# A change to a kernel

A Trainium2 kernel in Tile for eight cores. Each change is traced through the code before it is run; then its result is given, and at the end why.

## The inputs

From the reference program:

~~~python
D_MODEL = 1024
BATCH = 1
SEQ = 512
DEPTH = 2
N_META = 16
EXPAND = 2
D_INNER = EXPAND * D_MODEL
N_A = DEPTH // 2
N_B = DEPTH - N_A
GLA_HEADS = 4
GLA_DK_TOTAL = D_INNER // 2
GLA_HEAD_K = GLA_DK_TOTAL // GLA_HEADS
GLA_HEAD_V = D_INNER // GLA_HEADS
GLA_GATE_RANK = 16
GLA_GATE_NORMALIZER = 16.0
GLA_CHUNK = 16
GLA_IN_COLS = 2 * GLA_DK_TOTAL + D_INNER + GLA_GATE_RANK + D_INNER
FOX_HEADS = 16
FOX_HEAD_DIM = D_INNER // FOX_HEADS
FOX_BLOCK = 128
FOX_IN_COLS = 2 * D_INNER
KV_COLS = 2 * D_INNER + FOX_HEADS
RMS_EPS = 1e-6
NEG_INF = -1e30
kernel_name = "gla_fox_yoco_meta_hybrid"
_drawn_inputs = setup_float32
def setup_float32(seed: int = 0) -> dict:
    key = jax.random.key(0)
    ks = jax.random.split(key, 16)
    f32 = jnp.float32
    nrm = lambda k, shape, scale: jax.random.normal(k, shape, f32) * scale
    return {
        "x": nrm(ks[0], (BATCH, SEQ, D_MODEL), 1.0),
        "meta_tokens": nrm(ks[1], (N_META, D_MODEL), 1.0),
        "norm_g": 1.0 + nrm(ks[2], (DEPTH, D_MODEL), 0.02),
        "gla_w_in": nrm(ks[3], (N_A, D_MODEL, GLA_IN_COLS), D_MODEL ** -0.5),
        "gla_w_gate_up": nrm(ks[4], (N_A, GLA_GATE_RANK, GLA_DK_TOTAL), GLA_GATE_RANK ** -0.5),
        "gla_b_gate": nrm(ks[5], (N_A, GLA_DK_TOTAL), 0.02),
        "gla_head_norm_g": 1.0 + nrm(ks[6], (N_A, GLA_HEAD_V), 0.02),
        "gla_w_out": nrm(ks[7], (N_A, D_INNER, D_MODEL), 0.5 * D_INNER ** -0.5),
        "kv_norm_g": 1.0 + nrm(ks[8], (D_MODEL,), 0.02),
        "fox_w_kv": nrm(ks[9], (D_MODEL, KV_COLS), D_MODEL ** -0.5),
        "fox_b_forget": nrm(ks[10], (FOX_HEADS,), 0.02),
        "fox_w_in": nrm(ks[11], (N_B, D_MODEL, FOX_IN_COLS), D_MODEL ** -0.5),
        "fox_w_out": nrm(ks[12], (N_B, D_INNER, D_MODEL), 0.5 * D_INNER ** -0.5),
        "final_norm_g": 1.0 + nrm(ks[13], (D_MODEL,), 0.02),
    }
def setup_float32(seed=0):
    import zlib
    import numpy as np
    out = dict(_drawn_inputs(seed))
    spreads = {}
    factors = {'norm_g': 4.274,
     'gla_b_gate': 8.0,
     'gla_head_norm_g': 8.0,
     'kv_norm_g': 8.0,
     'fox_b_forget': 8.0,
     'final_norm_g': 2.746}
    for name, (base, spread) in spreads.items():
        noise = np.random.default_rng([zlib.crc32(name.encode()), seed]).standard_normal(out[name].shape)
        drawn = base * np.exp(spread * noise) if base else spread * noise
        out[name] = __import__('jax').numpy.asarray(drawn.astype(out[name].dtype))
    for name, factor in factors.items():
        out[name] = (out[name] * factor).astype(out[name].dtype)
    return out
def setup_inputs():
    return {k: jnp.asarray(v).astype(jnp.bfloat16) for k, v in setup_float32(0).items()}
~~~

## The kernel

This version passes the check below. Parts that the changes do not touch are left out, as marked.

~~~python
from contextlib import ExitStack
import numpy as np
import ml_dtypes
import concourse.bass as bass
import concourse.tile as tile
from concourse import mybir
ACT = mybir.ActivationFunctionType
ALU = mybir.AluOpType
BF = mybir.dt.bfloat16
F16 = mybir.dt.float16
F32 = mybir.dt.float32
U16 = mybir.dt.uint16
L = 528
HALF = 264
N = 88
M = 11
EPS = 1e-6
ALL8 = ("core_a", "core_b", "hbm")
HEAD4 = ("core_a", "core_b")
def input_shard_spec():
    return {
        "gla_w_gate_up": (None, None, HEAD4),
        "gla_b_gate": (None, HEAD4),
        "gla_w_out": (None, HEAD4, None),
        "fox_b_forget": (ALL8,),
        "fox_w_out": (None, ALL8, None),
    }
QI, QD, QL32, QL64 = 0, N, 2 * N, 2 * N + 32
KD, KL64, KL32 = 2 * N + 56, 3 * N + 56, 3 * N + 120
ETOT = 3 * N + 152
# ... lines 31 to 47 left out
def _pack(parts, dt):
    off, cols, o = {}, [], 0
    for k, v in parts.items():
        off[k] = (o, v.shape[1])
        o += v.shape[1]
        cols.append(v)
    return off, np.concatenate(cols, 1).astype(dt)
def _consts16():
    te, trem = _tables()
    a = np.arange(N)
    tri = (np.arange(128)[:, None] <= a[None, :]).astype(np.float64)
    return _pack({"te": te, "trem": trem, "id": np.eye(128), "tri": tri}, np.float16)
def _constsbf():
    neg = np.where(np.arange(N)[None, :] > np.arange(128)[:, None], 1e30, 0.0)
    return np.concatenate([np.eye(128), neg], 1).astype(ml_dtypes.bfloat16)
def _half_table():
    t = np.zeros((2, 128, N + 1))
    a = np.arange(N)
    t[1, a, a] = 1.0
    t[0, a[16:], a[16:]] = 1.0
    t[0, N + np.arange(16), np.arange(16)] = 1.0
    t[1, :, N] = 1.0
    return t.reshape(256, N + 1).astype(np.float16)
def _own_table():
    t = np.zeros((8, 128, 2 * M))
    m = np.arange(M)
    for c in range(8):
        t[c, c * M + m, m] = 1.0
        t[c, N + m, M + m] = 1.0
    return t.reshape(1024, 2 * M).astype(ml_dtypes.bfloat16)
def _sel_table():
    t = np.zeros((128, 2 * N))
    p = np.arange(N)
    t[8 + p % 8, p] = 1.0
    t[p[:, None], N + p[None, :]] = p[:, None] // 8 == p[None, :] // 8
    return t.astype(ml_dtypes.bfloat16)
class Plan:
    HOP = 0.17
    def __init__(self, arrivals, resources, fill):
        self.fill = fill
        self.window = 0.25
        self.lean = {"ACT": 0.0, "DVE": 0.0, "POOL": 0.0}
        self.free = {}
        self.time = dict(arrivals)
        self.res = {k: [0.0] * n for k, n in resources.items()}
        self.chains = []
    def add(self, gen, prio, after=0.0):
        self.chains.append([list(prio), gen, after, None, next(gen), (after, None)])
    def start(self, chain):
        engs, durs, deps, acq, rel, sig = chain[4]
        low = 0.0
        base, on = chain[5] if "^" in deps else chain[2:4]
        for d in deps:
            if d == "^":
                continue
            if d.lstrip("?") not in self.time:
                return None
            if d[0] == "?":
                continue
            low = max(low, self.time[d] + self.HOP)
        need = {}
        for a in acq:
            need[a] = need.get(a, 0) + 1
        for a, n in need.items():
            if len(self.res[a]) < n:
                return None
            low = max(low, sorted(self.res[a])[n - 1] + self.HOP)
        best = None
        for eng, dur in zip(engs, durs):
            t = base + (self.HOP if on not in (None, eng) else 0.03 if eng == "PE" else 0.12)
            t = max(t, self.free.get(eng, 0.0), low)
            cost = t + dur + (self.lean[eng] if len(engs) > 1 else 0.0)
            if best is None or cost < best[0]:
                best = (cost, t, eng, dur)
        return best[1:]
    def run(self):
        while self.chains:
            cand = [(self.start(c), i) for i, c in enumerate(self.chains)]
            cand = [(x, i) for x, i in cand if x is not None]
            assert cand, [c[4] for c in self.chains]
            first = min(x[0] for x, i in cand)
            (t, eng, dur), i = min(((x, i) for x, i in cand if x[0] <= first + self.window),
                                   key=lambda x: (self.chains[x[1]][0][0], x[0][0]))
            c = self.chains[i]
            engs, durs, deps, acq, rel, sig = c[4]
            if eng == "PE":
                self.fill(t - self.free.get(eng, 0.0))
            end = t + dur
            self.free[eng] = end
            for a in acq:
                self.res[a].sort()
                self.res[a].pop(0)
            for a in rel:
                a, _, lag = a.partition("@")
                self.res[a].append(end + float(lag or 0))
            for a in sig:
                a, _, lag = a.partition("@")
                self.time[a] = end + float(lag or 0)
            if "^" not in deps:
                c[5] = (c[2], c[3])
            if "^" not in deps or end >= c[2]:
                c[2], c[3] = end, eng
            if len(c[0]) > 1:
                c[0].pop(0)
            try:
                c[4] = c[1].send(eng)
            except StopIteration:
                self.chains.pop(i)
def step(eng, dur, deps="", acq="", rel="", sig=""):
    durs = dur if isinstance(dur, tuple) else (dur,)
    return eng.split("/"), durs, deps.split(), acq.split(), rel.split(), sig.split()
ORDER = []
AFTER = []
SLACK = (0.25, 0.0)
def pe(cols):
    return cols / 1950.0
def kernel(tc, ins, outs):
    nc = tc.nc
    out = outs[0]
    V, S, T, G = nc.vector, nc.scalar, nc.tensor, nc.gpsimd
    S.preload_act_table_set("natural_log_exp_and_others")
    o16, c16 = _consts16()
    d16 = nc.inline_tensor(c16, name="c16")
    dbf = nc.inline_tensor(_constsbf(), name="cbf")
    dhalf = nc.inline_tensor(_half_table(), name="chalf")
    dsel = nc.inline_tensor(_sel_table(), name="csel")
    down = nc.inline_tensor(_own_table(), name="cown")
    with ExitStack() as ctx:
        P = ctx.enter_context(tc.sbuf_pool(name="persist", bufs=1))
        W = ctx.enter_context(tc.sbuf_pool(name="work", bufs=2))
        PS = ctx.enter_context(tc.psum_pool(name="ps", bufs=1))
        def bank(shape, dt=F32):
            return PS.tile(shape, dt, tag="mm", name="mm", bufs=7)
        cid = nc.sync.partition_id()
        head = cid // 2
        half = cid % 2
        xin = ins["x"]
        def q_sync(dst, src):
            nc.sync.dma_start(out=dst, in_=src)
        def wload(dst, src):
            nc.sync.dma_start(out=dst, in_=src.rearrange("(k p) c -> p k c", p=128))
        xt = [P.tile([N + 16, 1024], BF, name="x0"), P.tile([N, 1024], BF, name="x1"), P.tile([N, 1024], BF, name="x2")]
        S.dma_start(out=xt[0][N:N + 16, :], in_=ins["meta_tokens"][:, :])
        q_sync(xt[0][16:N, :], xin[0, bass.ds(half * 264, 72), :])
        q_sync(xt[0][0:16, :], xin[0, bass.ds(half * 248, 16), :])
        gw = ins["gla_w_in"]
        wk = P.tile([128, 8, 256], BF, name="wk", tag="wk")
        wq = P.tile([128, 8, 256], BF, name="wq", tag="wq")
        wv = P.tile([128, 8, 512], BF, name="wv", tag="wv")
        wr = P.tile([128, 8, 512], BF, name="wr", tag="wr")
        wg = P.tile([128, 8, 16], BF, name="wg")
        rows1 = P.tile([16, 128], BF, name="rows1")
        rows = P.tile([20, 128], BF, name="rows")
        kbf = P.tile([128, 128 + N], BF, name="kbf")
        hsel = P.tile([128, N + 1], F16, name="hsel")
        k16 = P.tile([128, c16.shape[1]], F16, name="k16")
        wup = P.tile([17, 256], BF, name="wup")
        S.dma_start(out=rows1[:], in_=ins["norm_g"][:, :].flatten().rearrange("(k p) -> k p", p=128))
        S.dma_start(out=wup[0:16, :], in_=ins["gla_w_gate_up"][0, :, :])
        S.dma_start(out=wg[:], in_=gw[0, :, 4096:4112].rearrange("(k p) c -> p k c", p=128))
        G.dma_start(out=kbf[:], in_=dbf[:, :])
        G.dma_start(out=wup[16:17, :], in_=ins["gla_b_gate"][:, :])
        q_sync(hsel[:], dhalf[bass.ds(half * 128, 128), :])
        q_sync(xt[1][:], xin[0, bass.ds(half * 264 + 72, N), :])
        wload(wk[:], gw[0, :, bass.ds(head * 256 + 1024, 256)])
        q_sync(xt[2][:], xin[0, bass.ds(half * 264 + 160, N), :])
        wload(wv[:, :, 0:256], gw[0, :, bass.ds(head * 512 + 2048, 256)])
        q_sync(k16[:], d16[:, :])
        wload(wv[:, :, 256:512], gw[0, :, bass.ds(head * 512 + 2304, 256)])
        G.dma_start(out=rows[0:8, :], in_=ins["kv_norm_g"][:].rearrange("(k p) -> k p", p=128))
        G.dma_start(out=rows[8:16, :], in_=ins["final_norm_g"][:].rearrange("(k p) -> k p", p=128))
        G.dma_start(out=rows[16:20, :], in_=ins["gla_head_norm_g"][:, :].flatten().rearrange("(k p) -> k p", p=128))
        wload(wq[:], gw[0, :, bass.ds(head * 256, 256)])
        wload(wr[:, 0:4], gw[0, 0:512, bass.ds(head * 512 + 4112, 512)])
        wload(wr[:, 4:8], gw[0, 512:1024, bass.ds(head * 512 + 4112, 512)])
        voff = cid * 256
        kvw, fw = ins["fox_w_kv"], ins["fox_w_in"]
        w2 = dict((nm, P.tile([128, 8, 256], BF, name="w2" + nm)) for nm in "kq")
        wload(w2["k"][:], kvw[:, bass.ds(voff, 256)])
        wload(w2["q"][:], fw[0, :, bass.ds(voff, 256)])
        w2["v"] = P.tile([128, 8, 258], BF, name="w2v")
        bf_row = P.tile([1, 2], BF, name="bf_row")
        q_sync(bf_row[:], ins["fox_b_forget"][:].rearrange("(o c) -> o c", o=1))
        wo1 = P.tile([128, 4, 1024], BF, name="wo1")
        nc.sync.dma_start(out=wo1[:], in_=ins["gla_w_out"][0, :, :].rearrange("(k p) c -> p k c", p=128))
        wload(w2["v"][:, :, 0:256], kvw[:, bass.ds(voff + 2048, 256)])
        with nc.allow_non_contiguous_dma(reason="two forget columns"):
            wload(w2["v"][:, :, 256:258], kvw[:, bass.ds(cid * 2 + 4096, 2)])
        xo = []
        osel = P.tile([128, 2 * M], BF, name="osel")
        ksel = P.tile([N, 2 * N], BF, name="ksel")
        wo2 = []
        def late_loads():
            yield step("SP", 2.4, "rs21", sig="xo@2.0 ksel@2.2")
            for j in range(2):
                xo.append(P.tile([N + M, 1024], BF, name="xo%d" % j, tag="xo%d" % j))
            xo.append(P.tile([N + M, 1024], BF, name="xo2"))
# ... lines 245 to 253 left out
            w = w2["r"] = P.tile([128, 8, 256], BF, name="w2r")
            wload(w[:], fw[0, :, bass.ds(voff + 2048, 256)])
            yield step("SP", 1.6, "rb00 rb01 rb10 rb11 rb20 rb21", sig="wo2@2.0")
            w = P.tile([128, 2, 1024], BF, name="wo2", tag="wo2")
            wo2.append(w)
            nc.sync.dma_start(out=w[:], in_=ins["fox_w_out"][0, :, :].rearrange("(k p) c -> p k c", p=128))
        def c16v(name, n=None, m=None):
            o, w = o16[name]
            return k16[0:(n or 128), o:o + (m or w)]
        id16 = c16v("id")
        idb = kbf[:, 0:128]
        negm = kbf[:, 128:128 + N]
        ones_bf = P.tile([128, 128], BF, name="ones_bf")
        V.memset(ones_bf[:], 1.0)
        warm = P.tile([128, 256], BF, name="warm")
        V.memset(warm[:], 1.0)
        ones_row = P.tile([1, 128], BF, name="ones_row")
        V.memset(ones_row[:], 1.0)
        epsc = P.tile([128, 1], F32, name="epsc")
        V.memset(epsc[:], EPS)
        epsy = P.tile([128, 1], F32, name="epsy")
        V.memset(epsy[:], EPS / 4096.0)
        wps = PS.tile([128, 512], F32, name="wps")
        def fill(gap):
            cols = int((gap - 0.1) * 1500)
            while cols >= 128:
                c = min(cols, 256)
                T.matmul(wps[:, 0:c], ones_bf[:], warm[:, 0:c], start=True, stop=True)
                cols -= c
        fill(1.3)
        gains = P.tile([128, 36], F32, name="gains")
# ... lines 285 to 287 left out
        ghead = P.tile([128, 4], F32, name="ghead")
        sflag = P.tile([128, 1], F32, name="sflag")
        V.tensor_copy(sflag[:], hsel[:, N:N + 1])
        ktl = []
        gtl = []
        for b in range(3):
            t = P.tile([128, 2, 5, N], BF, name="ktd%d" % b)
            G.memset(t[:], 0.0)
            ktl.append(t)
            t = P.tile([128, N], F16, name="gtx%d" % b)
            V.memset(t[:], 1.0)
            gtl.append(t)
        KT = P.tile([128, 2, L], F16, name="KT")
        QT = P.tile([128, 2, L], F16, name="QT")
        SR = P.tile([128, 2, L], F16, name="SR")
        xv = P.tile([128, 5, 8, N], F16, name="xv", tag="wv")
        XV = [xv[:, t] for t in range(5)] + [P.tile([128, 8, N], F16, name="xv5", tag="xw0")[:]]
        V2 = [P.tile([N, 256], F16, name="V2_%d" % t) for t in range(6)]
        FL = [P.tile([N, 2, 2], F16, name="FL%d" % t) for t in range(6)]
        CB = P.tile([128, 2, L], F32, name="CB", tag="wq")
        h1 = [P.tile([128, 2 * M, 8], F16, name="h1_%d" % j) for j in range(3)]
        rs1 = [P.tile([128, 8, 64], F16, name="rs1_%d" % i) for i in range(2)]
        rs2 = [P.tile([128, 8, 64], F16, name="rs2_%d" % i) for i in range(2)]
        ra = [P.tile([128, 8, 8 * M], F16, name="ra%d" % j) for j in range(3)]
        rb = [P.tile([128, 2, 8, 8, M], F16, name="rb%d" % j) for j in range(3)]
        rc = [P.tile([128, 8, 8 * M], F16, name="rc%d" % t) for t in range(6)]
        rd = [P.tile([N, 8, 128], BF, name="rd%d" % t) for t in range(6)]
# ... lines 315 to 317 left out
        def send(dst, src, sem, **kw):
            n = cc.remote_dma_broadcast_einops(dst, src, remote_sem=cc.sems[sem], **kw)
            cc.wait_inc(cc.sems[sem], n, acquire=[dst])
        def evac(eng, dst, src, scale=None):
            if eng == "ACT":
                if scale is None:
                    S.copy(dst, src)
                else:
                    S.activation(dst, src, ACT.Copy, scale=scale)
            elif scale is None:
                V.tensor_copy(dst, src)
            else:
                V.tensor_scalar_mul(dst, src, scale)
        def on(e):
            return G if e == "POOL" else V
        def rstd_from(dst, src, n, inv, eps=None):
            S.activation(dst, src, ACT.Ln, bias=epsc[0:n, :] if eps is None else eps, scale=inv)
            S.activation(dst, dst, ACT.Exp, bias=0.0, scale=-0.5)
        def silu(dst, rp, shape, width, sig, gain=None):
            yield step("DVE", 0.07 + width * 1.04e-3, acq="sil", rel="ps")
            rcl = W.tile([128] + shape, F16, name="sil_r")
# ... lines 339 to 341 left out
            e = W.tile([128] + shape, F32, name="sil_e")
# ... lines 343 to 346 left out
            sg = W.tile([128] + shape, F16, name="sil_s")
# ... lines 348 to 356 left out
        B = [dict() for _ in range(3)]
        def more_gains():
            yield step("PE", 0.12, "rows", acq="ps")
            gps2 = bank([128, 20], BF)
            T.transpose(gps2[:], rows[:], idb[0:20, 0:20])
            yield step("DVE", 0.18, rel="ps", sig="gains")
            V.tensor_copy(gains[:, 16:36], gps2[:])
            V.tensor_scalar_mul(ghead[:], gains[:, 32:36], 1.0 / 64.0)
        bfb = P.tile([N, 2], F32, name="bfb")
        def bias():
            yield step("PE", 0.1, "bfr", acq="ps")
            bp = bank([N, 2])
            T.matmul(bp[:], ones_row[:, 0:N], bf_row[:], start=True, stop=True)
            yield step("DVE", 0.07, rel="ps", sig="bfb")
            V.tensor_copy(bfb[:], bp[:])
        pick = [("hsel", hsel[0:N + 16, 0:N]), ("kbf", idb[0:N, 0:N])]
        def prep0(b):
            d = B[b]
# ... lines 375 to 382 left out
            xw = d["xw"] = P.tile([128, 8, N], F16, name="xw%d" % b, tag="xw%d" % b)
            for a in range(2):
                e = yield step("ACT/DVE" if a else "DVE", (0.86, 0.43) if a else 0.43, "kbf" + " ^" * a, rel="ps", sig="xw%d" % b if a else "")
                g = gains[:, a * 4:a * 4 + 4]
                if e == "ACT":
# ... lines 388 to 391 left out
        def norm0(b):
            d = B[b]
            n = N if b else N + 16
            junk = W.tile([n, 1024], BF, name="junk", tag="z")
            rs = P.tile([n, 1], F32, name="xrs%d" % b)
            rq = P.tile([n, 1], F32, name="xrq%d" % b)
# ... lines 398 to 405 left out
            dg = P.tile([n, N], F16, name="dg%d" % b)
# ... lines 407 to 411 left out
            rn = d["rn"] = P.tile([128, N], F16, name="rn%d" % b)
            evac(e, rn[:], bp[:])
            e = yield step("DVE/POOL", (0.46, 1.5), "xw%d" % b, sig="xn%d" % b)
            d["xn"] = P.tile([128, 8, N], F16, name="xn%d" % b)
            on(e).tensor_mul(d["xn"][:], d["xw"][:], rn[:].unsqueeze(1).broadcast_to([128, 8, N]))
        def prep(b):
            d = B[b]
            rows_n = N
            junk = W.tile([N + 16, 1024], BF, name="junk", tag="z")
            rs = P.tile([N, 1], F32, name="xrs%d" % b)
            rq = P.tile([N, 1], F32, name="xrq%d" % b)
# ... lines 423 to 428 left out
            rstd_from(rs[0:rows_n, :], rs[0:rows_n, :], rows_n, 1.0 / 1024.0, rq[0:rows_n, :])
            yield step("DVE", 0.15, "kbf")
            dg = P.tile([N, N], F16, name="dg%d" % b)
            V.tensor_scalar_mul(dg[:], idb[0:N, 0:N], rs[:])
            xn = P.tile([128, 8, N], F16, name="xn%d" % b)
# ... lines 434 to 445 left out
        def gate(b):
            d = B[b]
            yield step("PE", 0.37, ("xn%d wg" if b > 1 else "xw%d wg") % b, acq="ps")
            xn = d["xn"] if b > 1 else d["xw"]
            gp = bank([16, N])
            for k in range(8):
                T.matmul(gp[:], wg[:, k, :], xn[:, k, :], start=k == 0, stop=k == 7)
            gt = gtl[b]
            if b > 1:
                e = yield step("ACT/DVE", (0.13, 0.16), rel="ps")
                evac(e, gt[0:16, :], gp[:])
            else:
                yield step("DVE", 0.16, "rn%d" % b, rel="ps")
                V.tensor_mul(gt[0:16, :], gp[:], d["rn"][0:16, :])
            yield step("PE", 0.14, "wup", acq="ps")
            lg = bank([N, 256])
            T.matmul(lg[:], gt[0:17, :], wup[:], start=True, stop=True)
            yield step("ACT", 0.27)
            ab = P.tile([N, 256], F32, name="ab%d" % b)
# ... lines 465 to 470 left out
            la = P.tile([N, 256], F16, name="la%d" % b)
            V.scalar_tensor_tensor(la[:], lg[:], 0.0, ab[:], op0=ALU.min, op1=ALU.subtract)
            d["la"] = la
        def kk(b):
            d = B[b]
            yield step("PE", pe(16 * N), ("xn%d wk" if b > 1 else "xw%d wk") % b, acq="ps")
            xn = d["xn"] if b > 1 else d["xw"]
            kp = bank([128, 2, N])
            for c in range(2):
                for k in range(8):
                    T.matmul(kp[:, c, :], wk[:, k, c * 128:(c + 1) * 128], xn[:, k, :], start=k == 0, stop=k == 7)
            e = yield step("ACT/DVE" if b > 1 else "DVE", (0.2, 0.25) if b > 1 else 0.25, "" if b > 1 else "rn%d" % b, rel="ps", sig="ks%d" % b)
            ks = P.tile([128, 2, N], F16, name="ks%d" % b)
# ... lines 484 to 488 left out
        def vv(b):
            d = B[b]
            yield step("PE", pe(16 * N), "xn%d wv0" % b, acq="ps")
            vp = bank([128, 4, N])
            for c in range(4):
                if c == 2:
                    yield step("PE", pe(16 * N), "wv1")
                for k in range(8):
                    T.matmul(vp[:, c, :], wv[:, k, c * 128:(c + 1) * 128], d["xn"][:, k, :], start=k == 0, stop=k == 7)
            e = yield step("ACT/DVE", (0.36, 0.44), rel="ps")
            vt = W.tile([128, 4, N], F16, name="vt", tag="u")
            evac(e, vt[:], vp[:], 1.0 / 16.0)
            yield step("PE", 0.28, "k16", acq="ps")
            vq = bank([N, 512], F16)
            for c in range(4):
                T.transpose(vq[:, c * 128:(c + 1) * 128], vt[:, c, :], id16)
            e = yield step("ACT/DVE", (0.48, 0.33), rel="ps", sig="vs%d" % b)
            vs = P.tile([N, 512], F16, name="vs%d" % b)
            evac(e, vs[:], vq[:])
            d["vs"] = vs
        def rem(b):
            d = B[b]
            yield step("PE", 0.3, "la%d ks%d k16" % (b, b), acq="ps ps ps")
            la, ks = d["la"], d["ks"]
            er = bank([N, 256])
# ... lines 514 to 519 left out
            for i in range(2):
                T.matmul(dps[:, i:i + 1], la[:, i * 128:(i + 1) * 128], k16[0:N, oe:oe + 1], start=True, stop=True)
            yield step("ACT", 0.27, acq="ers", rel="ps")
            ers = W.tile([N, 256], F32, name="ers")
            S.activation(ers[:], er[:], ACT.Exp)
            yield step("DVE", 0.34, rel="ps ers", sig="kr%d" % b)
            kr = P.tile([N, 256], F16, name="kr%d" % b)
# ... lines 527 to 529 left out
            dec = P.tile([128, 2], F32, name="dec%d" % b)
            S.activation(dec[:], dps[:], ACT.Exp)
            d["dec"] = dec
        def state(b):
# ... lines 534 to 540 left out
            st = P.tile([128, 2, 512], F16, name="st%d" % b)
# ... lines 542 to 550 left out
        def handoff(i):
            yield step("POOL", 0.1, "st2%d" % i, sig="rs1%d@0.85" % i)
            send(rs1[i][:], B[2]["st"][:, i, :].rearrange("p (r f) -> p r f", f=64), i, rearrange="R p S f -> S p R f")
            s2 = P.tile([128, 1024], F16, name="s2_%d" % i, tag="xo%d" % i)[:, 0:512].rearrange("p (h s f) -> p h s f", h=4, s=2)
            ev = rs1[i][:].rearrange("p (h s) f -> p h s f", s=2)[:, :, 0, :]
            for s in range(2):
                e = yield step("ACT/DVE", (0.32, 0.14), "rs1%d" % i + " ^" * s)
                evac(e, s2[:, :, s, :], ev)
            yield step("POOL", 0.1, sig="rs2%d@0.85" % i)
            send(rs2[i][:], s2.rearrange("p h s f -> p (h s) f"), 20 + i, rearrange="R p S f -> S p R f")
        def carry(b):
            yield step("DVE", 0.13, "dec%d" % (b - 1) + (" sc1" if b == 2 else ""), sig="sc%d" % b)
            sc = P.tile([128, 2], F32, name="sc%d" % b)
            if b == 1:
                V.tensor_scalar_mul(sc[:], B[0]["dec"][:], sflag[:])
            else:
                V.tensor_mul(sc[:], B[1]["sc"][:], B[1]["dec"][:])
            B[b]["sc"] = sc
        def qq(b):
            d = B[b]
            yield step("PE", pe(16 * N), "xn%d wq" % b, acq="ps")
            qp = bank([128, 2, N])
            for c in range(2):
                for k in range(8):
                    T.matmul(qp[:, c, :], wq[:, k, c * 128:(c + 1) * 128], d["xn"][:, k, :], start=k == 0, stop=k == 7)
            e = yield step("ACT/DVE", (0.2, 0.25), rel="ps", sig="q%d" % b)
            q = P.tile([128, 2, N], F16, name="qs%d" % b)
            evac(e, q[:], qp[:])
            d["q"] = q
        def ee(b):
            d = B[b]
            yield step("PE", pe(2 * ETOT), "la%d k16" % b, acq="ps ps")
            es = P.tile([128, 2, ETOT], F32, name="es%d" % b)
            d["es"] = es
            oe = o16["te"][0]
            eps_ = []
            for i in range(2):
                et = bank([128, ETOT])
                T.matmul(et[:], d["la"][:, i * 128:(i + 1) * 128], k16[0:N, oe:oe + ETOT], start=True, stop=True)
                eps_.append(et)
            for i in range(2):
                yield step("ACT", 0.42, "^" * i, rel="ps", sig="es%d" % b if i else "")
                S.activation(es[:, i, :], eps_[i][:], ACT.Exp)
        def lv(b):
            d = B[b]
            e = yield step("DVE/POOL", (0.6, 1.15), "q%d es%d ks%d" % (b, b, b), sig="lv%d" % b)
            q, ks, es, kt, E = d["q"], d["ks"], d["es"], ktl[b], on(e)
            d["ql32"] = P.tile([128, 2, 32], BF, name="ql32_%d" % b)
            d["ql64"] = P.tile([128, 2, 24], BF, name="ql64_%d" % b)
            E.tensor_mul(d["ql64"][:], q[:, :, 64:N], es[:, :, QL64:QL64 + 24])
            E.tensor_mul(d["ql32"][:], q[:, :, 32:64], es[:, :, QL32:QL32 + 32])
            E.tensor_mul(kt[:, :, 3, 0:64], ks[:, :, 0:64], es[:, :, KL64:KL64 + 64])
            E.tensor_mul(kt[:, :, 4, 0:32], ks[:, :, 0:32], es[:, :, KL32:KL32 + 32])
        def qix(b):
            d = B[b]
            e = yield step("DVE/POOL", (0.26, 0.45), "q%d es%d" % (b, b), sig="qi%d" % b)
            qi = P.tile([128, 2, N], F16, name="qi%d" % b)
            qx = P.tile([128, 2, N], F16, name="qx%d" % b)
            d["qi"], d["qx"] = qi, qx
            on(e).tensor_mul(qi[:], d["q"][:], d["es"][:, :, QI:QI + N])
            e = yield step("DVE/POOL", (0.26, 0.45), "sc%d" % b if b else "", sig="qx%d" % b)
            sc = d["sc"][:].unsqueeze(2).broadcast_to([128, 2, N]) if b else sflag[:].unsqueeze(1).broadcast_to([128, 2, N])
            on(e).tensor_mul(qx[:], qi[:], sc)
        def aa(b):
# ... lines 615 to 618 left out
            qd = P.tile([128, 2, N], BF, name="qd%d" % b)
# ... lines 620 to 637 left out
            at = P.tile([N, N], F16, name="at%d" % b)
            V.tensor_mul(at[:], ap[:], c16v("tri", N))
            d["at"] = at
        def rr(b):
            d = B[b]
            yield step("PE", pe(16 * N), "xn%d wr0 wr1 ?gains" % b, acq="ps")
            rp = bank([128, 4, N])
            for c in range(4):
                if c == 2:
                    yield step("PE", pe(16 * N))
                for k in range(8):
                    T.matmul(rp[:, c, :], wr[:, k, c * 128:(c + 1) * 128], d["xn"][:, k, :], start=k == 0, stop=k == 7)
            sr = P.tile([128, 4, N], F16, name="sr%d" % b)
            d["sr"] = sr
            yield from silu(sr[:], rp[:], [4, N], 4 * N, "sr%d" % b, ghead[:].unsqueeze(2).broadcast_to([128, 4, N]))
        def orms(b):
            d = B[b]
            yield step("ACT", 0.36, "u%d" % b, rel="ps", sig="sq%d" % b)
            sq = W.tile([128, 4, N], BF, name="sq")
# ... lines 657 to 662 left out
            rs = d["rs"] = P.tile([128, N], F32, name="ors%d" % b)
# ... lines 664 to 666 left out
        def oy(b):
# ... lines 668 to 680 left out
            u = W.tile([128, 4, N], F16, name="u", tag="u")
            V.tensor_mul(u[:], op[:], d["sr"][:])
            yield step("PE", pe(16 * N), "wo1", acq="ps ya")
            ys = []
            def ymm(hf):
                y = bank([128, 4, N])
                for k in range(4):
                    for c in range(4):
                        kc = (hf * 4 + k) * 128
                        T.matmul(y[:, k, :], wo1[:, c, kc:kc + 128], u[:, c, :], start=c == 0, stop=c == 3)
                ys.append(y)
            ymm(0)
            yield step("PE", pe(16 * N), acq="ps")
            ymm(1)
            ya = W.tile([128, N, 8], F16, name="ya", tag="ya", bufs=3)
# ... lines 696 to 700 left out
        def tok_major(y):
            return y[:].rearrange("p k n -> p n k")
        XR = {}
        XB = []
        def resid(j):
            yield step("PE", 0.2, "xo", acq="ps")
            xp = bank([128, 2 * M, 8])
            for k in range(8):
                T.matmul(xp[:, :, k], xo[j][:, k * 128:(k + 1) * 128], osel[0:N + M, :], start=True, stop=True)
            e = yield step("ACT/DVE", (0.2, 0.25), rel="ps", sig="xr%d" % j)
            XR[j] = P.tile([128, 2 * M, 8], BF, name="xr%d" % j)
            evac(e, XR[j][:], xp[:])
        def rms_steps(h, m, out):
            yield step("ACT", 0.2, rel="")
            sq = W.tile([128, 2 * M, 8], BF, name="hsq", bufs=4)
            S.activation(sq[:, 0:m, :], h, ACT.Square)
            yield step("PE", 0.2, acq="ps")
            sp = bank([128, m])
            for k in range(8):
                T.matmul(sp[:], ones_bf[:], sq[:, 0:m, k], start=k == 0, stop=k == 7)
            yield step("ACT", 0.42, rel="ps")
            rstd_from(out, sp[:], 128, 1.0 / 1024.0)
        def owner1(j):
# ... lines 724 to 730 left out
            r = P.tile([128, m], F32, name="hr%d" % j)
            yield from rms_steps(hp[:], m, r[:])
            yield step("DVE", 0.25)
            if not XB:
                XB.append(P.tile([128, 2048], F16, name="xb", tag="wo2"))
# ... lines 736 to 745 left out
        def fold(nm, g0):
            c = 258 if nm == "v" else 256
            for k in range(8):
                yield step("POOL", 0.57, "gains w2" + nm, sig="f" + nm if k == 7 else "")
                w = w2[nm]
                t = w2s[nm] = w[:].bitcast(F16)
                G.tensor_mul(t[:, k, :], w[:, k, :], gains[:, g0 + k:g0 + k + 1].broadcast_to([128, c]))
        def both(t, j):
            return t.rearrange("p c (h n) -> p c h n", h=2)[:, :, :, j * N:(j + 1) * N]
# ... lines 755 to 771 left out
        def relay(t):
            e = yield step("DVE/POOL", (0.25, 0.9), "rb%d%d" % (t % 3, t // 3), sig="xv%d" % t)
            on(e).tensor_copy(XV[t].rearrange("p k (r t) -> p k r t", t=M), rb[t % 3][:, t // 3].rearrange("p r k t -> p k r t"))
        def vproj(t):
# ... lines 776 to 781 left out
            f = P.tile([N, 2], F32, name="f%d" % t)
            ab = P.tile([N, 2], F32, name="fa%d" % t)
            V.tensor_add(f[:], vf[:, 256:258], bfb[:])
            yield step("DVE", 0.07, sig="f%d" % t)
            V.scalar_tensor_tensor(ab[:], f[:], -1.0, f[:], op0=ALU.mult, op1=ALU.min)
            yield step("ACT", 0.1)
            S.activation(ab[:], ab[:], ACT.Exp)
            yield step("ACT", 0.1)
            S.activation(ab[:], ab[:], ACT.Ln, bias=1.0)
            yield step("DVE", 0.07)
            V.scalar_tensor_tensor(f[:], f[:], 0.0, ab[:], op0=ALU.min, op1=ALU.subtract)
            yield step("DVE", 0.07)
            V.tensor_copy(FL[t][:, 0, :], f[:])
            yield step("DVE", 0.07, sig="FL%d" % t)
            V.tensor_sub(FL[t][:, 1, :], f[:], FL[t][:, 0, :])
        def vevac(t):
            e = yield step("ACT/DVE", (0.28, 0.34), "vp%d f%d" % (t, t), rel="ps", sig="V%d" % t)
            evac(e, V2[t][:], VP[t][:, 0:256])
        VP = {}
        def cum(t):
            t0 = t * N
            mk = t0 + N
            yield step("PE", 0.19, "FL%d" % t + (" CB%d" % (t - 1) if t else ""), acq="ps")
            cp = bank([128, 2, N])
            for h in range(2):
                for i in range(2):
                    T.matmul(cp[:, h, :], FL[t][:, i, h:h + 1].broadcast_to([N, 128]), c16v("tri", N), start=i == 0, stop=i == 1)
            e = yield step("ACT/DVE", (0.44, 0.32), rel="ps", sig="CB%d" % t)
            for h in range(2):
                if not t:
                    evac(e, CB[:, h, t0:mk], cp[:, h, :])
                elif e == "ACT":
                    S.activation(CB[:, h, t0:mk], cp[:, h, :], ACT.Identity, bias=CB[:, h, t0 - 1:t0])
                else:
                    V.tensor_scalar_add(CB[:, h, t0:mk], cp[:, h, :], CB[:, h, t0 - 1:t0])
        PP = {}
        SM, DN, PT = {}, {}, {}
        U2W = 12 * N
        WR = P.tile([128, U2W + 4 * 6 * N], F16, name="wr2", tag="wr")
        U = {}
        def scores(t, h):
            t0 = t * N
            mk = t0 + N
            segs = [(0, min(mk, 5 * N))] + ([(5 * N, mk)] if mk > 5 * N else [])
            need = " ".join("K%d" % j for j in range(min(t, 2) + 1)) + " Q%d" % (t % 3)
            yield step("PE", pe(mk + N), need + " ?CB%d" % t, acq=" ".join(["ps"] * len(segs)) + " p")
            sps = []
            for a, e in segs:
                sp = bank([N, e - a])
                has = e == mk
                T.matmul(sp[:], QT[:, h, t0:mk], KT[:, h, a:e], start=True, stop=not has)
                if has:
                    T.matmul(sp[:, t0 - a:e - a], idb[0:N, 0:N], negm[0:N, :], start=False, stop=True)
                sps.append(sp)
            yield step("DVE", 0.08 + 0.19 * (len(segs) - 1) + mk * 1.04e-3, "CB%d" % t, acq="z", rel=" ".join(["ps"] * len(segs)))
            z = W.tile([N, L], F32, name="z", tag="z")
            mx = W.tile([N, 2], F32, name="mx", bufs=4)
            last = len(segs) - 1
            for i, (a, e) in enumerate(segs):
                V.tensor_tensor_reduce(out=z[:, a:e], in0=sps[i][:], in1=CB[0:N, h, a:e], op0=ALU.add, op1=ALU.min, scale=1.0,
                                       scalar=mx[:, 0:1] if i else 3e38, accum_out=mx[:, i:i + 1])
            yield step("ACT", 0.3 + mk * 0.83e-3, rel="z", sig="e%d%d" % (t, h))
            p = W.tile([N, L], F16, name="p", bufs=4)
            if t not in SM:
                SM[t] = W.tile([N, 2], F32, name="sm")
            S.activation(p[:, 0:mk], z[:, 0:mk], ACT.Exp, bias=mx[:, last:last + 1], scale=-1.0, accum_out=SM[t][:, h:h + 1])
            PP[t, h] = p
        def norm(t):
            yield step("DVE", 0.07, "e%d0 e%d1" % (t, t))
            V.reciprocal(SM[t][:], SM[t][:])
            e = yield step("DVE/POOL", (0.26, 0.45), sig="n%d" % t)
            DN[t] = W.tile([N, 2, N], F16, name="dn")
            on(e).tensor_mul(DN[t][:], id16[0:N, 0:N].unsqueeze(1).broadcast_to([N, 2, N]), SM[t][:].unsqueeze(2).broadcast_to([N, 2, N]))
        def tr(t, h):
            mk = t * N + N
            nb = 1 + (t == 5)
            yield step("PE", pe(mk), "n%d" % t, acq="ps pts" + " ps" * (nb - 1), rel="p@0.2")
            p, dn = PP[t, h], DN[t]
            pts = PT[t, h] = WR[:, U2W + len(PT) % 4 * 6 * N:][0:N, 0:6 * N].rearrange("p (j n) -> p j n", n=N)
            groups = [list(range(t + 1))] if nb == 1 else [[0, 1, 2], [3, 4, 5]]
            pt = []
            for js in groups:
                b = bank([N, len(js), N])
                pt.append(b)
                for i, j in enumerate(js):
                    T.matmul(b[:, i, :], p[:, j * N:(j + 1) * N], dn[:, h, :], start=True, stop=True)
            for js, b in zip(groups, pt):
                n = len(js) * N
                e = yield step("ACT/DVE", (0.06 + n * 0.83e-3, 0.07 + n * 1.04e-3), "^" if js[0] else "", rel="ps", sig="pt%d%d" % (t, h) if js[-1] == t else "")
                evac(e, pts[:, js[0]:js[-1] + 1, :], b[:])
        def pv(t):
            t0 = t * N
            mk = t0 + N
            yield step("PE", pe(2 * mk), "pt%d0 pt%d1 " % (t, t) + " ".join("V%d" % i for i in range(t + 1)) + " ?SR%d" % (t % 3), acq="ps", rel="pts pts")
            op = bank([128, 2, N])
            for h in range(2):
                for j in range(t + 1):
                    T.matmul(op[:, h, :], V2[j][:, h * 128:(h + 1) * 128], PT[t, h][:, j, :], start=j == 0, stop=j == t)
            yield step("DVE", 0.26, "SR%d" % (t % 3), rel="ps", sig="uu%d" % t)
            U[t] = WR[:, t * 2 * N:(t + 1) * 2 * N].rearrange("p (h n) -> p h n", h=2)
            V.tensor_mul(U[t], op[:], SR[:, :, t0:mk])
        def y2(t):
            yield step("PE", pe(8 * N), "uu%d wo2" % t, acq="ps ya")
            yb = W.tile([128, N, 8], F16, name="yb", tag="ya", bufs=3)
            ys = []
            for hf in range(2):
                if hf:
                    yield step("PE", pe(8 * N), acq="ps")
                y = bank([128, 4, N])
                for k in range(4):
                    for i in range(2):
                        kc = (hf * 4 + k) * 128
                        T.matmul(y[:, k, :], wo2[0][:, i, kc:kc + 128], U[t][:, i], start=i == 0, stop=i == 1)
                ys.append(y)
            for hf in range(2):
                e = yield step("ACT/DVE", (0.36, 0.44), "^" * hf, rel="ps", sig="yb%d" % t if hf else "")
                evac(e, yb[:, :, hf * 4:hf * 4 + 4], tok_major(ys[hf]))
            yield step("POOL", 0.1)
            send(rc[t][:], yb[:].rearrange("p (s t) k -> p s (t k)", t=M), 8 + t, rearrange="R p S f -> S p R f")
            yield step("SP", 0.5, rel="ya@0.1", sig="rc%d@0.25" % t)
        GT, SUM = [], []
        def tail_consts():
            yield step("PE", 0.07, "ksel rows", acq="ps")
            g = bank([N, 128])
            T.matmul(g[:], ksel[0:20, 0:N], rows[:], start=True, stop=True)
            e = yield step("ACT/DVE", (0.17, 0.2), rel="ps")
            GT.append(P.tile([N, 128], F32, name="gt"))
            evac(e, GT[0][:], g[:])
            e = yield step("DVE/POOL", (0.15, 0.3), sig="gT")
            SUM.append(P.tile([N, N], F32, name="sum"))
            on(e).tensor_copy(SUM[0][:], ksel[0:N, N:2 * N])
        def owner2(t):
            j, h = t % 3, t // 3
            yield step("PE", pe(9 * 128), "rc%d h1%d" % (t, j), acq="ps")
            hp = bank([N, 128])
            T.matmul(hp[:], h1[j][:, h * M:(h + 1) * M, :].rearrange("p t k -> p (t k)"), id16, start=True, stop=False)
            for i in range(8):
                T.matmul(hp[:], rc[t][:, i, :], id16, start=False, stop=i == 7)
            yield step("ACT", 0.26)
            sq = W.tile([N, 128], BF, name="sq2")
            ss = W.tile([N, 1], F32, name="ss2", bufs=3)
            S.activation(sq[:], hp[:], ACT.Square, scale=1.0 / 32.0, accum_out=ss[:])
            yield step("PE", 0.08, "gT", acq="ps")
            sp = bank([N, 1])
            T.matmul(sp[:], SUM[0][:], ss[:], start=True, stop=True)
            yield step("ACT", 0.4, rel="ps")
            r = W.tile([N, 1], F32, name="r2", bufs=3)
            rstd_from(r[:], sp[:], N, 1.0)
            yield step("DVE", 0.27, rel="ps")
            xf = P.tile([N, 128], BF, name="xf%d" % t)
            V.scalar_tensor_tensor(xf[:], hp[:], r[:], GT[0][:], op0=ALU.mult, op1=ALU.mult)
            yield step("POOL", 0.1)
            send(rd[t][:], xf[:], 14 + t, repeat="R p f -> S p R f")
            yield step("SP", 0.5, sig="rd%d@1.15" % t)
        def final(t):
            yield step("SP", 1.0, "rd%d" % t)
            if t == 0:
                nc.sync.dma_start(out=out[0, 6:72, :].flatten().rearrange("(r q d) -> q r d", r=6, d=128), in_=rd[0][:, 2:8, :])
                nc.sync.dma_start(out=out[0, 0:6, :].flatten().rearrange("(q d) -> q d", d=128), in_=rd[0][40:N, 1, :])
            else:
                nc.sync.dma_start(out=out[0, t * N - 16:t * N + N - 16, :].flatten().rearrange("(r q d) -> q r d", r=8, d=128), in_=rd[t][:])
        plan = Plan(
            dict(x0=3.75, kbf=3.9, hsel=4.3, wg=4.2, x1=5.15, x2=7.65, wk=7.1, wup=7.1, wv0=9.25, k16=9.8, wv1=11.4, rows=5.5,
                 wq=13.0, wr0=14.6, wr1=16.2, w2k=17.75, w2q=19.35, bfr=19.6, wo1=22.75, w2v=24.7),
            dict(ps=7, ers=2, sil=2, ya=3, z=2, p=4, pts=4),
            fill)
        chains = []
        for b in range(3):
            chains += ([prep(b)] if b > 1 else [prep0(b), norm0(b)]) + [gate(b), kk(b), vv(b), rem(b), state(b)]
        chains += [handoff(0), handoff(1)]
        chains.append(more_gains())
        chains += [carry(1), carry(2)]
        for b in range(3):
            chains += [oy(b), orms(b), resid(b), owner1(b), qq(b), ee(b), lv(b), aa(b), qix(b), rr(b)]
        chains += [late_loads(), bias()]
        for nm, g0 in (("k", 16), ("q", 8), ("v", 16), ("r", 8)):
            chains.append(fold(nm, g0))
        chains.append(tail_consts())
        for t in range(8):
            if t < 3:
                chains += [proj("k", t), proj("q", t)]
            if t < 6:
                chains += [relay(t), vproj(t), vevac(t), cum(t), scores(t, 0), scores(t, 1)]
            if t and t < 4:
                chains += [proj("r", t - 1)]
            if t and t < 7:
                chains += [norm(t - 1), tr(t - 1, 0), tr(t - 1, 1), pv(t - 1), y2(t - 1)]
            if t > 1:
                i = t - 2
                chains += [owner2(i), final(i)]
        for i, c in enumerate(chains):
            plan.add(c, ORDER[i] if ORDER else [i], AFTER[i] if AFTER else 0.0)
        plan.window, plan.lean["ACT"] = SLACK
        plan.free["PE"] = 3.5
        with tc.manual_schedule():
            plan.run()
        print("PLAN", {k: round(v, 1) for k, v in plan.time.items()})
~~~

## The check

Each version is built for the chip and then run in the instruction-level simulator with its race detector on. The run must end, and the outputs must be finite and agree with the reference within bounds. A version can fail by a data race, a semaphore race, a deadlock, NaN or inf, wrong values, a read of memory that it has not written, or a refusal by the build. The simulator fills memory that was never written with NaN and refuses most reads of bytes that still belong to an earlier tile. Tile gives a tile its slot at its first write; tiles of one tag take their slots in the order in which the code first writes them, while other ready work may be reordered; a deadlock over slots is found when the kernel is built.

## Change 1, to the kernel above

~~~diff
--- before.py
+++ after.py
@@ -156,9 +156,170 @@
 def step(eng, dur, deps="", acq="", rel="", sig=""):
     durs = dur if isinstance(dur, tuple) else (dur,)
     return eng.split("/"), durs, deps.split(), acq.split(), rel.split(), sig.split()
-ORDER = []
-AFTER = []
-SLACK = (0.25, 0.0)
+ORDER = [
+    [-68.32, 92.34, 255.57],
+    [740.63, 662.19, 628.4, 641.05, 811.17, 864.78, 1202.79],
+    [-396.99, -459.91, -678.34, -397.94, -773.76, -561.26, -843.76],
+    [220.84, -278.76],
+    [297.53, 204.68, 187.72, 409.68, 322.57],
+    [-491.21, -375.4, -33.36, -700.61],
+    [111.36, 42.1, -113.57],
+    [-522.43, -128.43, -255.66],
+    [699.97, 749.6, 627.31, 570.79, 426.06, 280.39, 619.09],
+    [-208.86, 155.0, -79.43, -121.91, 75.41, 163.87, 320.61],
+    [271.19, 489.47],
+    [212.15, 200.8, 470.14, 295.28, 323.89],
+    [81.68, 124.29, 15.76, 170.06],
+    [-162.58, -105.48, -280.18],
+    [670.62, 563.11, 298.56, 542.35, 607.41, 356.83, 680.22],
+    [-260.28, -323.32, -177.04, -205.29, 103.78, -287.95, -111.4],
+    [-86.02, 139.0],
+    [480.38, 540.21, 261.83, 311.95, 374.51],
+    [-503.56, -287.42, -258.36, -339.28],
+    [262.86, 72.43, 32.5],
+    [-140.87, -338.18, -488.33, -621.15],
+    [114.51, 530.18, 535.05, 26.67],
+    [110.8, -307.87],
+    [298.37],
+    [-1013.4],
+    [185.36, 364.16, -116.55, 28.45, 284.59, 395.84, 477.63],
+    [484.82, 714.7, 323.07, 803.95],
+    [158.85, -215.26],
+    [16.12, -280.17, -120.39, -157.63, -194.08, -306.76, 111.77, -107.57],
+    [-101.89, -20.55],
+    [-532.64, -499.79, -599.46],
+    [-139.25],
+    [-265.09, -390.48, -554.96],
+    [-96.22, -504.25],
+    [-412.1, -386.96, -293.05, -248.76, -146.18, -264.41, -221.66, -429.73],
+    [140.92, 94.24, 298.38, -99.34, 175.61, -79.92, -107.48],
+    [343.0, 167.54, 290.35, 596.67],
+    [576.79, 244.71],
+    [-400.69, -577.48, -524.86, -271.44, -350.03, -449.27, -248.11, -584.78],
+    [-317.78, -226.9],
+    [-588.7, -381.35, -648.72],
+    [-20.46],
+    [-409.54, -196.58, -39.86],
+    [189.21, -252.82],
+    [625.26, 484.5, 380.11, 480.77, 474.92, 55.78, 359.08, 344.46],
+    [139.82, 55.87, 161.09, 167.07, 132.77, 219.69, 126.02],
+    [-198.16, -31.15, -215.53, -197.9],
+    [521.57, 300.53],
+    [-104.78, -229.41, -368.11, -349.82, -397.77, -431.18, -302.45, -347.84],
+    [302.12, 312.22],
+    [383.78, 176.54, 344.56],
+    [83.5],
+    [-14.71, 60.38, 86.36],
+    [-338.67, -169.87],
+    [101.76, -50.69, 67.1, 152.87, 379.12, 173.5, 276.57, 407.54],
+    [143.01, 153.62, 670.33],
+    [348.28, 378.69],
+    [-65.36, 55.32, -209.22, -362.69, -411.27, -727.1, -508.77, -539.78],
+    [358.0, 425.05, 299.74, 315.91, 182.2, 127.64, 238.71, 147.67],
+    [705.63, 88.47, 286.35, 529.86, 419.88, 468.53, 542.4, 386.76],
+    [240.4, 162.53, 327.46, 84.82, 197.76, 251.45, 376.86, 385.24],
+    [-282.8, -584.87, -434.86],
+    [-171.94, -1.63, -96.66],
+    [92.03, 46.24, 698.62],
+    [398.27],
+    [506.15, 387.3, 348.45, 254.27, 304.39, 379.36, 306.42, 761.69],
+    [-519.83],
+    [478.01, 581.61],
+    [99.14, -147.93, 162.47],
+    [621.12, 613.73, 120.86],
+    [593.25, -10.29, 145.37],
+    [122.28, 136.15, 86.7],
+    [-40.06],
+    [639.27, 542.88, 926.37, 630.54, 599.93, 726.33, 680.58, 775.14],
+    [-283.26],
+    [774.27, 679.49],
+    [261.27, 295.66, 133.13],
+    [668.58, 205.04, 102.8],
+    [173.43, 92.03, 83.59, 393.29, 284.28, -26.19, 495.23],
+    [972.94, 729.37],
+    [259.4, 549.81],
+    [-214.74, -157.61],
+    [-228.87, -193.56],
+    [215.67, 80.38, 344.77, -25.62, 327.47, 320.36],
+    [-367.78, 83.31, -201.99],
+    [105.1, -81.29, -229.24],
+    [115.6],
+    [588.21, 487.05, 144.27, 378.41, 101.56, 349.96, 503.35, 347.62],
+    [-47.91],
+    [138.9, -278.14],
+    [-78.75, -347.35, -210.67],
+    [-278.97, -736.04, -585.0],
+    [523.39, 533.98, 451.49, 559.03, 603.99, 704.03, 384.13],
+    [512.67, 645.3],
+    [448.24, 180.19],
+    [-653.61, 177.42],
+    [-208.27, 208.12],
+    [-54.75, -564.23, 24.44, -38.98, 24.44, -549.04],
+    [-191.74, -214.14, -319.29, -355.54, -377.51, -380.93, -456.44],
+    [164.22],
+    [543.85],
+    [-13.83, -124.02, -23.83, -144.41, -62.83, -138.52, -111.59, -319.45],
+    [-169.12],
+    [-314.35, -411.2],
+    [-384.97, -247.52, -390.38],
+    [352.26, 580.24, 748.34],
+    [182.92, 4.8, -287.4, -17.94, 241.62, -121.58, 113.5],
+    [151.34, -17.01],
+    [583.1, 527.71],
+    [545.41, 619.33],
+    [-1115.45, -837.17],
+    [-119.0, 136.68, 389.85, -64.85, 377.99, 431.22],
+    [404.77, 586.07, 455.82, 527.11, 442.85, 601.46, 729.51],
+    [28.27],
+    [126.47],
+    [944.94, 832.56, 896.09, 665.73, 683.46, 857.6, 296.55, 501.49],
+    [288.04],
+    [811.81, 987.09],
+    [183.05, 254.98, -155.61],
+    [-306.71, -253.42, -133.06],
+    [196.04, 797.96],
+    [840.92, 1392.54],
+    [862.2, 964.44],
+    [-97.94, 402.08],
+    [-185.6, -20.22, -120.04, 192.23, -106.36, -213.38],
+    [-185.82, 160.15, -55.53, -289.96, -73.47, -300.92, -301.02],
+    [-201.41],
+    [-211.12],
+    [-172.44, 143.21, 184.96, 224.22, 396.22, 407.56, 424.96, 508.16],
+    [-690.29],
+    [46.44, -105.16],
+    [-987.87, -478.88, -765.79],
+    [-317.91, -389.98, -247.17],
+    [437.98, 330.93],
+    [-100.18, -646.57],
+    [228.15, 266.45],
+    [637.21, 1071.81],
+    [399.11, 186.91, 224.72, 303.83, 64.76, -49.71],
+    [277.18, 360.95, 562.2, 366.61, 507.55, 437.12, 403.66],
+    [-569.21],
+    [-211.74, 222.3],
+    [152.55, -447.65, -517.71],
+    [588.43, 620.82, 881.17],
+    [89.14, 549.9],
+    [-44.87, -17.6, -106.6, -94.2, -229.94, -442.81],
+    [642.16, 595.78, 379.72, 666.56, 358.42, 569.48, 517.13],
+    [-36.23],
+    [181.63, 249.0, 56.69, 83.67, 8.35, 45.34, 273.48],
+    [406.38],
+]
+AFTER = [
+    0.00, 0.00, 0.00, 0.00, 0.00, 0.00, 18.42, 0.00, 0.00, 0.00, 0.00, 0.00, 0.00, 0.00, 7.49, 0.00,
+    0.00, 0.00, 0.00, 0.00, 0.00, 0.00, 6.51, 0.00, 0.00, 0.00, 0.00, 0.00, 0.00, 0.00, 0.00, 0.00,
+    22.36, 0.00, 19.78, 0.00, 31.29, 0.00, 0.00, 23.75, 0.00, 0.00, 0.00, 0.00, 20.95, 33.26, 0.00,
+    0.00, 0.00, 23.00, 26.47, 31.48, 27.69, 31.97, 25.26, 0.00, 26.60, 0.00, 40.45, 0.00, 0.00,
+    35.08, 0.00, 0.00, 0.00, 0.00, 41.12, 0.00, 0.00, 0.00, 43.85, 58.00, 40.22, 42.34, 0.00, 45.51,
+    0.00, 0.00, 55.50, 0.00, 0.00, 0.00, 0.00, 62.94, 48.02, 48.00, 0.00, 0.00, 53.36, 0.00, 0.00,
+    0.00, 52.39, 0.00, 0.00, 68.32, 0.00, 0.00, 65.81, 72.97, 0.00, 39.05, 0.00, 0.00, 51.78, 0.00,
+    57.36, 0.00, 0.00, 0.00, 0.00, 63.85, 0.00, 0.00, 0.00, 0.00, 43.85, 0.00, 0.00, 0.00, 54.11,
+    0.00, 0.00, 0.00, 0.00, 0.00, 0.00, 0.00, 52.14, 0.00, 0.00, 0.00, 0.00, 0.00, 65.26, 0.00,
+    0.00, 0.00, 63.86, 0.00, 0.00, 0.00, 0.00, 0.00, 67.97, 0.00, 0.00, 0.00, 0.00,
+]
+SLACK = (0.02, 0.0)
 def pe(cols):
     return cols / 1950.0
 def kernel(tc, ins, outs):
@@ -941,8 +1102,8 @@
             else:
                 nc.sync.dma_start(out=out[0, t * N - 16:t * N + N - 16, :].flatten().rearrange("(r q d) -> q r d", r=8, d=128), in_=rd[t][:])
         plan = Plan(
-            dict(x0=3.75, kbf=3.9, hsel=4.3, wg=4.2, x1=5.15, x2=7.65, wk=7.1, wup=7.1, wv0=9.25, k16=9.8, wv1=11.4, rows=5.5,
-                 wq=13.0, wr0=14.6, wr1=16.2, w2k=17.75, w2q=19.35, bfr=19.6, wo1=22.75, w2v=24.7),
+            dict(x0=4.2, kbf=3.9, hsel=4.35, wg=4.15, x1=5.15, x2=7.45, wk=6.9, wup=5.2, wv0=9.0, k16=9.6, wv1=11.2, rows=6.9,
+                 wq=12.8, wr0=14.4, wr1=16.0, w2k=17.6, w2q=19.2, bfr=19.4, wo1=22.5, w2v=24.5),
             dict(ps=7, ers=2, sil=2, ya=3, z=2, p=4, pts=4),
             fill)
         chains = []
@@ -975,4 +1136,3 @@
         plan.free["PE"] = 3.5
         with tc.manual_schedule():
             plan.run()
-        print("PLAN", {k: round(v, 1) for k, v in plan.time.items()})
~~~

### Trace

1. Hunks in the diff's order.
 - `ORDER = []` becomes a list of priority lists, `AFTER = []` a list of earliest start times, and `SLACK` goes from `(0.25, 0.0)` to `(0.02, 0.0)`. They feed `plan.add(c, ORDER[i] if ORDER else [i], AFTER[i] if AFTER else 0.0)` and `plan.window`. They touch no tile, shape or semaphore directly, but they can alter the emission order, the engine chosen for each "ACT/DVE" or "DVE/POOL" step, and the number of filler matmuls.
 - The arrivals dict gets new numbers, for example `x0=4.2`, `wup=5.2`, `rows=6.9`.
 - The `print("PLAN", ...)` line goes.

2. Do the list lengths match the chains? The first loop gives 7 + 7 + 6 = 20. Two handoffs give 22, more_gains 23, two carries 25. Three times ten gives 55, late_loads and bias 57, four folds 61, tail_consts 62. The last loop adds 6 proj k/q, 36 for relay through scores, 3 proj r, 30 for norm/tr/tr/pv/y2 and 12 owner2/final, so 87. The total is 149. ORDER counted entry by entry ends at index 148, `[406.38]`. AFTER rows hold 16, 16, 15, 14, 15, 15, 15, 15, 15 and 13, which is 149. There is no IndexError.

3. Do the entries land on the right chains? Index 4 has five numbers and `vv` yields five times. Index 20 has four and `handoff` yields four. Index 24 has one (`carry(2)`). Indices 57 to 60 have eight each (`fold`). Index 83 has six (`y2(0)`). Indices 141 and 142 have three each, which is `tr(5, h)` with `nb = 2`. Index 98 has seven (`owner2(0)`). A short list would also be harmless, since `if len(c[0]) > 1: c[0].pop(0)` keeps the last value. The lists fit this chain order.

4. Can a reordered plan read a tile before its writer is emitted? `start` returns None while `d.lstrip("?") not in self.time`, so a step with a named dependency is emitted only after the step that signals it. `rr` reads `ghead`, written in `more_gains`, and names `?gains`. `scores` names every needed K and Q, and `?CB`; its DVE step names CB. `pv` names `pt%d0 pt%d1`, all the V and `?SR`. `owner2` names `rc` and `h1`. `cum(t)` names `CB(t-1)`. For the printed chains the order of write before read does not rest on priorities.

5. Do changed arrival numbers make a DMA race? The numbers only enter `self.time` and the computed start times. The loads are emitted before the plan starts, and the tiles they fill are ordinary pool tiles, for which semaphores are generated from the access history. An arrival that is too early costs a wait, nothing more.

6. PSUM: tag "mm" has `bufs=7` and `ps=7`. Each `acq="ps"` step takes one for each `bank`, and release comes no earlier than the last reader's step. `scores` takes one or two, `tr(5)` takes two, `ee` two. `start` refuses when `len(self.res[a]) < n`, so at most seven are held whatever the priorities. `wps` holds the eighth bank and fills touch only it. Closed by the counter.

7. Among the counted SBUF tags: `z` 2, `p` `bufs=4` with `p=4`, `ya` `bufs=3` with `ya=3`. The counter protects these in any order, apart from the `junk` tiles on tag `z`, which it does not count. The plan could get stuck if p were held by four unpaired halves; `assert cand` would then stop the build. AFTER holds `tr(1,1)` (index 95) to 68.32 and `tr(4,0)` (index 134) to 65.26, but lower bounds in time never remove a candidate, so they cannot trigger the assert alone.

8. Tags that the plan does not count: `sm` and `dn`, two slots each. `sm` lives from the first exponential of t to `norm(t)`; `dn` from norm to both transposes. Could three be open? Q1 (index 71) is held to 58.0, so scores for t = 1 and 4 come after it. Q2 has 48.0, K2 48.02, `scores(3,0)` 51.78, `vproj(5)` 52.14, and `scores(5)` has strongly negative priorities (-987.87, -317.91). So 0, 3, 2 and 5 can go first and 1 and 4 last, and the late transposes of 1 and 4 then hold exactly the two `dn` slots. No third norm is shown to be forced in between, though the full trip cannot be replayed by hand.

9. Tag `u`, two slots, shared by `vt` and `u`. `vv(0)` transposes at priority 409.68, `vv(1)` at 295.28, while `vv(2)` starts its projections at 480.38 and 540.21. When PE is contended and a bank is free, the first two transposes precede the third projection, so the third `vt` finds a slot. The intermediate engine times are not fully computable here; nothing shows three open at once.

10. The ring in `WR`: `pts` uses `len(PT) % 4`, while the counter `pts=4` counts only quantity. If pv runs out of order with tr, a fifth tr could take a part whose pv is still to come, giving finite wrong values. Does the new order do that? `tr(1,0)` has priority -653.61 and `tr(1,1)` waits to 68.32, so the part of `(1,0)` is long-lived. An overwrite needs four further transposes before `pv(1)`. With the order of step 8 the calls after `(1,0)` are `(4,0)`, `(4,1)` and `(1,1)`, three in all, which reach only the other three parts. One more, such as a late `tr(5)`, would collide.

11. For the earlier rounds the SR bounds matter: proj r 0 has 55.5, r 1 52.39, r 2 57.36. Tiles 0 and 3 share SR0 and 2 and 5 share SR2, so pairs such as (0, 3) then (2, 5) would drain roughly as they filled. The printed lines allow this order but do not prove it, because `proj` and `state` are partly left out.

12. Are reused P tags safe? `wr2` takes the slot of `wr`, `CB` that of `wq`, `xv` that of `wv`, `xv5` that of `xw0`, `s2_i` and `xo` share, `xb` and `wo2` share. The first write of `wo2` is gated by six `rb` signals, and `xo` by `rs21`. `CB` follows from the FL chain, which depends on `rb`, long after every `wq` read. The gate on `wo2` is a data dependency, not a time; `CB` comes after the `wq` reads of `qq(1)` and `qq(2)` only by the plan's order.

13. Engine choice: a step moved from DVE to POOL uses SBUF operands only (`lv`, `qix`, `relay`, `norm`). PSUM reads are listed as ACT/DVE, so GpSimd never meets PSUM, which the Trainium skill's PSUM page forbids.

14. Weighing: index alignment is exact and the data dependencies are order-proof. The riskiest access is the `WR` ring write in `tr` while `tr(1,1)` is held back, with the two-slot `dn` next; the bounds on Q1, `tr(4,0)` and `tr(1,1)` put tiles 1 and 4 last, which fits both. The forecast is a pass, with wrong values or a slot deadlock as the remaining chance.

Verdict before the run: it passes the check (chance of passing: 77 in 100).

### Result

The version deadlocked.

~~~text
concourse.bass_interp.DeadlockException: Deadlock detected!
Tile sm_1836 (needed by I-1837, InstActivation from kernel.py::1008) is waiting for a slot of tag 'sm' (without tag= or offset=, a tile's tag is its name) of pool 'work' (bufs=2); all of that tag's slots are held by sm_1796, sm_1804.
If the tiles on a line above must be live at the same time, raise bufs= for their tag or give some of them another tag.
Core 0, ins I-1845, InstActivation from kernel.py::1008 deadlocked waiting for instruction I-1837, InstActivation from kernel.py::1008 to start in instruction I-1845
Core 0, ins I-1847, InstReciprocal from kernel.py::1012 deadlocked waiting for instruction I-1845, InstActivation from kernel.py::1008 to complete in instruction I-1847
Core 0, ins I-1847, InstReciprocal from kernel.py::1012 deadlocked waiting for instruction I-1837, InstActivation from kernel.py::1008 to complete in instruction I-1847
Core 0, ins I-1848, InstTensorTensor from kernel.py::1043 deadlocked waiting for instruction I-1847, InstReciprocal from kernel.py::1012 to start in instruction I-1848
Core 0, ins I-1852, InstTensorTensor from kernel.py::1015 deadlocked waiting for instruction I-1847, InstReciprocal from kernel.py::1012 to complete in instruction I-1852
Core 0, ins I-1852, InstTensorTensor from kernel.py::1015 deadlocked waiting for instruction I-1837, InstActivation from kernel.py::1008 to complete in instruction I-1852
Core 0, ins I-1852, InstTensorTensor from kernel.py::1015 deadlocked waiting for instruction I-1845, InstActivation from kernel.py::1008 to complete in instruction I-1852
Core 0, ins I-1852, InstTensorTensor from kernel.py::1015 deadlocked waiting for instruction I-1848, InstTensorTensor from kernel.py::1043 to start in instruction I-1852
Core 0, ins I-1862, InstMatmult from kernel.py::1055 deadlocked waiting for instruction I-1848, InstTensorTensor from kernel.py::1043 to complete in instruction I-1862
Core 0, ins I-1863, InstMatmult from kernels/tile_
~~~

## Trying a fix

At the exponential in `scores` (line 1008), I-1837 writes `sm_1836` but finds both slots of tag `sm` held by `sm_1796` and `sm_1804`. I-1845, also line 1008, queues behind it. The reciprocal I-1847 (1012) needs both, and I-1852 (1015), I-1848 (1043) and I-1862 (1055) follow; the last line is cut. So the new `ORDER`, `AFTER` and `SLACK` open three query tiles before either older one is normalised, which step 8 thought unlikely. Each open `sm` holds at least one of the four counted `p`, so four slots bound it. A new `dn` needs two `p` and each older one keeps at least one, so three suffice. Enlarging them keeps the order. `len(PT) % 4` ignores which part `pv` freed, so let a free list choose. `ss2` and `r2` are also uncounted: six chains, three slots.

~~~diff
--- before.py
+++ after.py
@@ -978,4 +978,5 @@
         PP = {}
         SM, DN, PT = {}, {}, {}
+        RING, PART = [0, 1, 2, 3], {}
         U2W = 12 * N
         WR = P.tile([128, U2W + 4 * 6 * N], F16, name="wr2", tag="wr")
@@ -1005,5 +1006,5 @@
             p = W.tile([N, L], F16, name="p", bufs=4)
             if t not in SM:
-                SM[t] = W.tile([N, 2], F32, name="sm")
+                SM[t] = W.tile([N, 2], F32, name="sm", bufs=4)
             S.activation(p[:, 0:mk], z[:, 0:mk], ACT.Exp, bias=mx[:, last:last + 1], scale=-1.0, accum_out=SM[t][:, h:h + 1])
             PP[t, h] = p
@@ -1012,5 +1013,5 @@
             V.reciprocal(SM[t][:], SM[t][:])
             e = yield step("DVE/POOL", (0.26, 0.45), sig="n%d" % t)
-            DN[t] = W.tile([N, 2, N], F16, name="dn")
+            DN[t] = W.tile([N, 2, N], F16, name="dn", bufs=3)
             on(e).tensor_mul(DN[t][:], id16[0:N, 0:N].unsqueeze(1).broadcast_to([N, 2, N]), SM[t][:].unsqueeze(2).broadcast_to([N, 2, N]))
         def tr(t, h):
@@ -1019,5 +1020,6 @@
             yield step("PE", pe(mk), "n%d" % t, acq="ps pts" + " ps" * (nb - 1), rel="p@0.2")
             p, dn = PP[t, h], DN[t]
-            pts = PT[t, h] = WR[:, U2W + len(PT) % 4 * 6 * N:][0:N, 0:6 * N].rearrange("p (j n) -> p j n", n=N)
+            part = PART[t, h] = RING.pop(0)
+            pts = PT[t, h] = WR[:, U2W + part * 6 * N:][0:N, 0:6 * N].rearrange("p (j n) -> p j n", n=N)
             groups = [list(range(t + 1))] if nb == 1 else [[0, 1, 2], [3, 4, 5]]
             pt = []
@@ -1039,4 +1041,5 @@
                 for j in range(t + 1):
                     T.matmul(op[:, h, :], V2[j][:, h * 128:(h + 1) * 128], PT[t, h][:, j, :], start=j == 0, stop=j == t)
+            RING.extend([PART[t, 0], PART[t, 1]])
             yield step("DVE", 0.26, "SR%d" % (t % 3), rel="ps", sig="uu%d" % t)
             U[t] = WR[:, t * 2 * N:(t + 1) * 2 * N].rearrange("p (h n) -> p h n", h=2)
@@ -1081,5 +1084,5 @@
             yield step("ACT", 0.26)
             sq = W.tile([N, 128], BF, name="sq2")
-            ss = W.tile([N, 1], F32, name="ss2", bufs=3)
+            ss = W.tile([N, 1], F32, name="ss2", bufs=6)
             S.activation(sq[:], hp[:], ACT.Square, scale=1.0 / 32.0, accum_out=ss[:])
             yield step("PE", 0.08, "gT", acq="ps")
@@ -1087,5 +1090,5 @@
             T.matmul(sp[:], SUM[0][:], ss[:], start=True, stop=True)
             yield step("ACT", 0.4, rel="ps")
-            r = W.tile([N, 1], F32, name="r2", bufs=3)
+            r = W.tile([N, 1], F32, name="r2", bufs=6)
             rstd_from(r[:], sp[:], N, 1.0)
             yield step("DVE", 0.27, rel="ps")
~~~

Four `sm` and three `dn` slots cover every order that the `p` counter admits, and the `pts` counter guarantees `RING` an entry at each `tr`. The additions cost 64 bytes per partition for `sm`, 352 for `dn` and 192 for `ss2` and `r2`, against a total that is not fully printed. The remaining risk is a later fault that the deadlock hid, such as a cross-core send or a left-out uncounted tag. A pass is likely. Chance of passing: 87 in 100.

The patched version passed the check.

The pass confirms that more slots cure the deadlock while `ORDER`, `AFTER` and `SLACK` stay whole; it was not run on a chip. The cure costs only SBUF. Neither `dn`, `ss2` and `r2` nor the `RING` list was tested alone, so no run proves them needed. Tag `u`, shared by `vt` and `u`, still has two slots that the planner does not count; another order should be checked against it.

## Why change 1 failed

The message and the build's slot rule decide the case: a tag's slots are held until the last use of their tiles, and `SM[t]` takes one at the first exponential of t and keeps it until the diagonal multiply in `norm(t)`. No planner resource counts that. Before the change `ORDER` was empty, so the chain index was the priority, with both heads of t adjacent; that tended to keep the open tiles at two.

On a chip. The build stops while the instructions are being ordered, so no program exists and nothing reaches a chip.

The trace in hindsight. Step 8 went wrong. It named the right tags, then closed with "No third norm is shown to be forced in between". It tested for a third `norm`, but an `sm` slot is taken earlier, at the first exponential. It also assumed that tiles run in finished pairs. The priorities speak against that: `scores(3,0)` has `[-384.97, -247.52, -390.38]` (index 104) while `scores(3,1)` has `[352.26, 580.24, 748.34]` (index 105), and the exponential of `scores(5,0)` has -765.79 (index 131). Heads of one tile can thus be spread apart, and `p=4` allows this. `AFTER` also holds `norm(3)` (index 120) to 54.11, a bound on the release of an `sm` slot that step 8 did not list. The message does not say which three query tiles were open; these entries only show that such an order is allowed. Comparing the planner's resources with the rotating tags would also have shown `ss2` and `r2`, which step 8 left out. Step 14 built its forecast on step 8's order and ranked the `WR` write and `dn` as the main risks, while the run stopped at `sm`.

Step 9's doubt about `u` is not borne out: the patched version leaves that tag unchanged and passed. Step 10's fear for `WR` is not settled by these two runs, since the deadlock came first and the patched version picks its parts from `RING`. Step 10 also misread an entry: -653.61 stands at index 95, which is `tr(1,1)`; `tr(1,0)` is index 94 with `[448.24, 180.19]`.

To carry over. When a change reorders a hand-made schedule, list each rotating tag that the schedule's own counters do not cover, and count how many of its tiles can be open from first write to last use under the new priorities.
